# A change to a kernel

A Trainium2 kernel in raw Bass. Each change is traced through the code before it is run; then its result is given, and at the end why.

## The inputs

From the reference program:

~~~python
D_MODEL = 1024
BATCH = 1
SEQ = 256
DEPTH = 2
GRID_W = 64
NA_HEADS = 8
NA_HEAD_DIM = 64
NA_WIDTH = NA_HEADS * NA_HEAD_DIM
NA_KH_MAX = 8
NA_KW = 16
FN_GROUPS = 8
FN_GROUP_DIM = 64
FN_WIDTH = FN_GROUPS * FN_GROUP_DIM
LRU_BLOCKS = 8
LRU_BLOCK_DIM = 64
LRU_WIDTH = LRU_BLOCKS * LRU_BLOCK_DIM
LRU_C = 8.0
CONV_W = 4
CONV_PAD_LEFT = 2
N_BRANCH = 3
BRANCH_WIDTH = 512
SPLITS = [NA_WIDTH, 2 * NA_WIDTH, 3 * NA_WIDTH, 3 * NA_WIDTH + FN_WIDTH,
          3 * NA_WIDTH + FN_WIDTH + LRU_WIDTH, 3 * NA_WIDTH + FN_WIDTH + 2 * LRU_WIDTH]
IN_COLS = 3 * NA_WIDTH + FN_WIDTH + 2 * LRU_WIDTH + N_BRANCH * D_MODEL
D_FF = 3 * D_MODEL
N_EXPERTS = 8
TOP_K = 2
D_FF_EXPERT = D_FF // TOP_K
N_DENSE = (DEPTH + 1) // 2
N_MOE = DEPTH // 2
RMS_EPS = 1e-6
kernel_name = 'hybrid_na_fnet_rglru_moe_encoder'
_drawn_inputs = setup_inputs
def setup_inputs(seed: int = 0) -> dict:
    key = jax.random.key(seed)
    ks = jax.random.split(key, 24)
    f32 = jnp.float32
    def nrm(kk, shape, scale):
        return jax.random.normal(kk, shape, f32) * scale
    a_c = jax.random.uniform(ks[11], (DEPTH, 2, LRU_WIDTH), f32, 0.9, 0.999)
    a_base = a_c ** (1.0 / LRU_C)
    lru_lambda = jnp.log(a_base) - jnp.log1p(-a_base)
    return {
        'x': nrm(ks[0], (BATCH, SEQ, D_MODEL), 1.0),
        'norm_mix_g': 1.0 + nrm(ks[1], (DEPTH, D_MODEL), 0.02),
        'w_in': nrm(ks[2], (DEPTH, D_MODEL, IN_COLS), D_MODEL ** -0.5),
        'b_in': nrm(ks[3], (DEPTH, IN_COLS), 0.02),
        'na_rpb': nrm(ks[4], (DEPTH, NA_HEADS, 2 * NA_KH_MAX - 1, 2 * NA_KW - 1), 0.02),
        'conv_w': nrm(ks[5], (DEPTH, CONV_W, LRU_WIDTH), CONV_W ** -0.5),
        'conv_b': nrm(ks[6], (DEPTH, LRU_WIDTH), 0.02),
        'lru_wa': nrm(ks[7], (DEPTH, 2, LRU_BLOCKS, LRU_BLOCK_DIM, LRU_BLOCK_DIM), LRU_BLOCK_DIM ** -0.5),
        'lru_ba': nrm(ks[8], (DEPTH, 2, LRU_WIDTH), 0.02),
        'lru_wx': nrm(ks[9], (DEPTH, 2, LRU_BLOCKS, LRU_BLOCK_DIM, LRU_BLOCK_DIM), LRU_BLOCK_DIM ** -0.5),
        'lru_bx': nrm(ks[10], (DEPTH, 2, LRU_WIDTH), 0.02),
        'lru_lambda': lru_lambda,
        'w_branch': nrm(ks[12], (DEPTH, N_BRANCH, BRANCH_WIDTH, D_MODEL), BRANCH_WIDTH ** -0.5),
        'w_out': nrm(ks[13], (DEPTH, D_MODEL, D_MODEL), D_MODEL ** -0.5),
        'norm_ffn_g': 1.0 + nrm(ks[14], (DEPTH, D_MODEL), 0.02),
        'ffn_w_gu': nrm(ks[15], (N_DENSE, D_MODEL, 2 * D_FF), D_MODEL ** -0.5),
        'ffn_w_down': nrm(ks[16], (N_DENSE, D_FF, D_MODEL), D_FF ** -0.5),
        'router_w': nrm(ks[17], (N_MOE, D_MODEL, N_EXPERTS), D_MODEL ** -0.5),
        'moe_w_gu': nrm(ks[18], (N_MOE, N_EXPERTS, D_MODEL, 2 * D_FF_EXPERT), D_MODEL ** -0.5),
        'moe_w_down': nrm(ks[19], (N_MOE, N_EXPERTS, D_FF_EXPERT, D_MODEL), D_FF_EXPERT ** -0.5),
        'final_g': 1.0 + nrm(ks[20], (D_MODEL,), 0.02),
    }
def setup_inputs(seed=0):
    import zlib
    import numpy as np
    out = dict(_drawn_inputs(seed))
    spreads = {}
    factors = {'na_rpb': 14.599, 'lru_ba': 26.001, 'lru_bx': 7.631, 'final_g': 8.692}
    for name, (base, spread) in spreads.items():
        noise = np.random.default_rng([zlib.crc32(name.encode()), seed]).standard_normal(out[name].shape)
        drawn = base * np.exp(spread * noise) if base else spread * noise
        out[name] = __import__('jax').numpy.asarray(drawn.astype(out[name].dtype))
    for name, factor in factors.items():
        out[name] = (out[name] * factor).astype(out[name].dtype)
    return out
~~~

## The kernel

This version passes the check below. Parts that the changes do not touch are left out, as marked.

~~~python
import math
from contextlib import ExitStack
import numpy as np
import concourse.bass as bass
from concourse import mybir
F32 = mybir.dt.float32
F32R = mybir.dt.float32r
U32 = mybir.dt.uint32
I32 = mybir.dt.int32
ALU = mybir.AluOpType
ACT = mybir.ActivationFunctionType
AX_X = mybir.AxisListType.X
GELU_C = math.sqrt(2 / math.pi)
P = 128
SEQ, D = 256, 1024
TT = SEQ // P
KC = D // P
GRID_W = 64
ROWS = SEQ // GRID_W
HEADS, HD = 8, 64
KH_MAX, KW = 8, 16
BR = 512
BC = BR // P
IN_COLS = 3 * BR + BR + 2 * BR + 3 * D
D_FF = 3 * D
E, FE = 8, D_FF // 2
SCALE = HD ** -0.5
# ... lines 28 to 32 left out
RH = 4
CUT, CUT_MOE = 512, 704
AHEAD = RH - 1
UF, UX, Q, K, V, UG = 3, 4, 0, 1, 2, 5
GROUPS = [UF, UX, Q, K, V, UG] + list(range(6, 12))
GATE0 = 6
U_IN = 4 * len(GROUPS)
BRANCHES = [(dg, k) for dg in range(2) for k in (1, 2, 0)]
U_BR = 2 * len(BRANCHES)
U_OUT = KC
U_MIX = U_IN + U_BR + U_OUT
FF_STEPS = D_FF // 512
U_FF = 12 * FF_STEPS
FE_STEPS = FE // 512
U_EX = 12 * FE_STEPS
BASE_MIX = [0, U_MIX + U_FF]
BASE_FF = U_MIX
# ... lines 50 to 83 left out
def build(nc, x, norm_mix_g, w_in, b_in, rpb, conv_w, conv_b, lru_wa, lru_ba, lru_wx, lru_bx,
          lru_lambda, w_branch, w_out, norm_ffn_g, ffn_w_gu, ffn_w_down, router_w, moe_w_gu,
          moe_w_down, final_g, consts, out):
    with ExitStack() as ctx:
        def sb(name, shape, dt=F32):
            return ctx.enter_context(nc.sbuf_tensor(name, shape, dt))
        def sem(name):
            return ctx.enter_context(nc.semaphore(name))
# ... lines 92 to 95 left out
        xh = sb("xh", [P, KC, SEQ], F32R)
        xl = sb("xl", [P, KC, SEQ], F32R)
        yh = sb("yh", [P, 3 * BC, SEQ], F32R)
        yl = sb("yl", [P, 3 * BC, SEQ], F32R)
        gates = sb("gates", [P, 3 * KC, SEQ])
        gflat = gates[:, :, :].rearrange("p c s -> p (c s)")
# ... lines 102 to 107 stand in the diff
        q_t = sb("q_t", [P, BC, SEQ])
        k_t = sb("k_t", [P, BC, SEQ])
        v_t = sb("v_t", [P, TT, BR])
# ... lines 111 to 115 left out
        row = sb("row", [P, D])
        p_t = sb("p_t", [P, 2, SEQ])
        pt_t = sb("pt_t", [P, 2, SEQ])
        cst = sb("cst", [P, C_COLS])
        col = sb("col", [P, 192])
        col2 = sb("col2", [P, 120])
# ... lines 122 to 129 stand in the diff
        cnt_i = sb("cnt_i", [P, 2], I32)
        eps_t = sb("eps_t", [P, 1])
        ps = ctx.enter_context(nc.psum_tensor("ps", [P, 8, 512], F32))
        ux_in = ux_t[:, :, 2:2 + SEQ]
        cflat = conv_t[:, :, :].rearrange("p c s -> p (c s)")
        ident = cst[:, C_ID:C_ID + P]
        tri = cst[:, C_TRI:C_TRI + P]
        ones = cst[:, C_ONE:C_ONE + P]
# ... lines 138 to 142 left out
        O_LAM = O_BX + 4 * BC
        N_COL = O_LAM + 4 * BC
# ... lines 145 to 150 stand in the diff
        oh1 = small[:, 48:64].rearrange("p (t e) -> p t e", t=TT)
        oh2 = small[:, 64:80].rearrange("p (t e) -> p t e", t=TT)
        mask = small[:, 80:104].rearrange("p (t e) -> p t e", t=TT)
        comb = small[:, 104:128].rearrange("p (t e) -> p t e", t=TT)
        pos = small[:, 128:152].rearrange("p (t e) -> p t e", t=TT)
        wtop = small[:, 152:168].rearrange("p (t e) -> p t e", t=TT)
        cnt = small[:, 168:176]
        cmax = small[:, 176:177]
# ... lines 159 to 164 left out
        yhf = yh[:, :, :].rearrange("p c s -> p (c s)")
        ylf = yl[:, :, :].rearrange("p c s -> p (c s)")
        xhf = xh[:, :, :].rearrange("p c s -> p (c s)")
        xlf = xl[:, :, :].rearrange("p c s -> p (c s)")
        raw_full = [sem(f"raw_full{i}") for i in range(RAW)]
        hi_done, lo_dve, lo_pool, unit_used = sem("hi_done"), sem("lo_dve"), sem("lo_pool"), sem("unit_used")
# ... lines 171 to 179 stand in the diff
            sem("conv_ok"), sem("lru_ps"), sem("lru_tanh"), sem("lru_dec"), sem("mult_in"), sem("mult_ok"), sem("scanned"))
        gelu_in, gelu_t, yc_ok, yc_h, yc_l = sem("gelu_in"), sem("gelu_t"), sem("yc_ok"), sem("yc_h"), sem("yc_l")
        s_ps, s_max, p_exp, p_norm, pt_ps, pt_ok, av_ps, ya_h, ya_l = (
# ... lines 183 to 194 stand in the diff
        def group_end(l, n):
            return BASE_MIX[l] + (4 * (n + 1) if n < len(GROUPS) else U_IN + 2 * (n + 1 - len(GROUPS)))
# ... lines 197 to 304 left out
        def _(pool):
            def lo(base, k, i=0, per=0):
                u = base + k
                cut = CUT_MOE if base >= BASE_MOE else CUT
                pool.wait_ge(hi_done, i * per + (u + 1))
                pool.tensor_tensor(w_lo[:, u % RH, cut:], raw[:, u % RAW, cut:],
                                   w_hi[:, u % RH, cut:].bitcast(F32), ALU.subtract).then_inc(lo_pool, 1)
            def load_row(src, offset, read=None, count=0):
                if read is not None:
                    pool.wait_ge(read, count)
                pool.dma_start(row[:, :], bass.AP(src.tensor, offset, [[0, P], [1, D]])).then_inc(row_in, 16)
            def mask_tables(l, hp):
# ... lines 317 to 319 left out
                pool.tensor_tensor(bias_t[:, n * hp:n * hp + n, :], bias_t[:, n * hp:n * hp + n, :], m,
                                   ALU.add).then_inc(bias_ok, 1)
# ... lines 322 to 328 stand in the diff
                        load_row(norm_ffn_g, l * D, evac_d, evacs(DVE_EVACS, l, GROUPS.index(V)))
                    lo(BASE_MIX[l], k)
# ... lines 331 to 337 stand in the diff
                for k in range(4):
                    lo(BASE_FF + U_FF - 4, k)
# ... lines 340 to 343 left out
            load_row(norm_mix_g, 0)
            pool.memset(ux_t[:, :, :], 0.0).then_inc(zeroed, 1)
            pool.wait_ge(const_in, 16)
# ... lines 347 to 353 stand in the diff
            with pool.If(most > FIRST_SLOTS):
                experts(1)
        @block.scalar
        def _(act):
            links = [0]
            def link(ins):
                links[0] += 1
                ins.then_inc(act_link, 1)
                act.wait_ge(act_link, links[0])
            def hi(base, k, i=0, per=0):
                u = base + k
                act.wait_ge(raw_full[u % RAW], 16 * (per // RAW) * i + 16 * (u // RAW + 1))
                if u >= RH:
# ... lines 367 to 390 stand in the diff
                norm_hi(2 * l)
                for k in range(U_MIX):
                    if k + AHEAD < U_MIX:
                        hi(B, k + AHEAD)
                    n = k // 4 - 1
                    if k <= U_IN and k % 4 == 0 and n >= 0 and ACT_EVACS[n]:
# ... lines 397 to 400 left out
                        if g == Q:
                            for m in range(2):
                                i = act.activation(q_t[:, m, :], ps[:, b0, SEQ * m:SEQ * m + SEQ], ACT.Identity,
                                                   scale=SCALE, bias=col2[:, O_BQ + 4 * l + m:O_BQ + 4 * l + m + 1])
# ... lines 405 to 480 left out
                    for dg in range(2):
                        if k == U_IN + 6 * (dg + 1) + 1:
                            for b in range(2):
                                act.wait_ge(merged, 4 * l + 2 * dg + b + 1)
                                at = 1024 * dg + 512 * b
                                act.activation(xhf[:, at:at + 512], gflat[:, at:at + 512],
                                               ACT.Copy, scale=0.5).then_inc(mh_ok, 1)
            def step_hi(n, dst, i=0, per=0):
                act.wait_ge(prod_ok, i * per + n)
# ... lines 490 to 498 stand in the diff
                    if n > 1:
                        act.wait_ge(prod_ok, i + (n - 1))
# ... lines 501 to 514 left out
                for k in range(4):
                    hi(B + U_FF - 4, k)
                    if k == 1:
                        act.wait_ge(unit_used, B + U_FF - 4)
                        step_hi(FF_STEPS, yhf[:, 0:1024])
            def experts(p):
                B = BASE_MOE + p * E * U_EX
                ff = E * FE_STEPS
                def silu(e, s):
# ... lines 524 to 529 stand in the diff
                        act.activation(xg_h[:, 512 * b:512 * b + 512], ps[:, 6 + b, :], ACT.Copy).then_inc(xgh_ok, 1)
                def rows_hi(n, e):
                    act.wait_ge(unit_used, e * U_EX + (B + (E * U_EX if n % (E + 1) == 0 else 0)))
                    for b in range(2):
                        ins = act.activation(ys_h[:, 512 * b:512 * b + 512], ps[:, 4 + b, :], ACT.Copy,
                                             scale=slot_w)
                        ins.then_inc(ysh_ok, 1)
                def product_hi(e, s):
                    act.wait_ge(at_ps, e * FE_STEPS + at_count(p, s))
# ... lines 539 to 548 stand in the diff
                    for k in range(AHEAD):
                        hi(B, k, e, U_EX)
                    rows_hi((E + 1) * p + 1, e)
                    for k in range(AHEAD, U_EX):
# ... lines 553 to 559 left out
                        if k == 16 + AHEAD:
                            act.wait_ge(gt_ps, e + (E * p + 1))
                            act.activation(gt_t[:, :, :].rearrange("p t s -> p (t s)"), ps[:, 6, 0:2 * P], ACT.Copy)\
                               .then_inc(gt_ok, 1)
                            act.activation(slot_w, ps[:, 6, 2 * P:2 * P + 1], ACT.Copy).then_inc(gt_ok, 1)
                        if k == 20 + AHEAD:
# ... lines 566 to 571 stand in the diff
                rows_hi((E + 1) * (p + 1), 0)
# ... lines 573 to 595 stand in the diff
            def link(ins):
                links[0] += 1
                ins.then_inc(dve_link, 1)
                dve.wait_ge(dve_link, links[0])
            def lo(base, k, i=0, per=0):
                u = base + k
                cut = CUT_MOE if base >= BASE_MOE else CUT
                dve.wait_ge(hi_done, i * per + (u + 1))
# ... lines 604 to 632 stand in the diff
                        lo(B, k + AHEAD)
                    n = k // 4 - 1
                    if k <= U_IN and k % 4 == 0 and n >= 0 and DVE_EVACS[n]:
                        g = GROUPS[n]
                        dve.wait_ge(unit_used, group_end(l, n))
                        b0 = 2 * (n % 2)
                        bc = l * NB + 4 * g
                        if g in (UF, V):
                            dve.wait_ge(row_in, 16 * (3 * l + 2))
                            for t in range(TT):
                                dst = uf_t[:, BR * t:BR * t + BR] if g == UF else v_t[:, t, :]
# ... lines 644 to 768 left out
                    if U_IN < k <= U_IN + U_BR and (k - U_IN) % 2 == 0:
# ... lines 770 to 779 left out
                        if nb % 3 == 2:
# ... lines 781 to 786 left out
                            for b in range(2):
                                at = 1024 * dg + 512 * b
                                dve.tensor_tensor(gflat[:, at:at + 512], gflat[:, at:at + 512],
                                                  gflat[:, 2048 + at:2048 + at + 512], ALU.add).then_inc(merged, 1)
                    for dg in range(2):
                        if k == U_IN + 6 * (dg + 1) + 1:
                            for b in range(2):
                                dve.wait_ge(mh_ok, 4 * l + 2 * dg + b + 1)
                                at = 1024 * dg + 512 * b
# ... lines 796 to 803 stand in the diff
                if n > 1:
# ... lines 805 to 809 left out
            def step_lo(n, at, width, i=0, per=0):
                dve.wait_ge(ah_ok, i * per + n)
                dve.tensor_tensor(ylf[:, at:at + width], prod_t[:, 0:width], yhf[:, at:at + width].bitcast(F32),
                                  ALU.subtract).then_inc(al_ok, 1)
# ... lines 814 to 821 stand in the diff
                with dve.Fori(0, FF_STEPS - 1) as i:
                    for k in range(12):
                        lo(B + 8, k, i, 12)
# ... lines 825 to 828 left out
                for k in range(4):
                    lo(B + U_FF - 4, k)
                    if k == 0:
# ... lines 832 to 839 stand in the diff
                                            pos[:, t, bass.ds(e, 1)] if not isinstance(e, int) else pos[:, t, e:e + 1],
                                            mask[:, t, bass.ds(e, 1)] if not isinstance(e, int) else mask[:, t, e:e + 1],
                                            ALU.is_equal, ALU.mult)
                ins.then_inc(g_ok, 1)
            def experts(p):
                B = BASE_MOE + p * E * U_EX
                def product_rows(s, e):
# ... lines 847 to 851 left out
                    dve.tensor_tensor(prod_t[:, 0:512], ps[:, 2 * (s % 2) + 1, :], silu_t[:, 0:512],
                                      ALU.mult).then_inc(prod_ok, 1)
                def product_lo(s, e):
                    dve.wait_ge(ah_ok, e * FE_STEPS + ff_count(p, 0, s))
# ... lines 856 to 861 stand in the diff
                        dve.tensor_tensor(xg_l[:, 512 * b:512 * b + 512], ps[:, 6 + b, :],
                                          xg_h[:, 512 * b:512 * b + 512].bitcast(F32), ALU.subtract).then_inc(xgl_ok, 1)
                def rows_lo(n, e):
                    for b in range(2):
                        dve.wait_ge(ysh_ok, e * 2 + (2 * (n - 1) + b + 1))
                        dve.scalar_tensor_tensor(out=ys_l[:, 512 * b:512 * b + 512], in0=ps[:, 4 + b, :], scalar=slot_w,
                                                 in1=ys_h[:, 512 * b:512 * b + 512].bitcast(F32), op0=ALU.mult,
                                                 op1=ALU.subtract).then_inc(ysl_ok, 1)
                def scatter_add(n, e):
                    for q in range(4):
                        t, half = q // 2, q % 2
                        dve.wait_ge(sc_ps, e * 4 + (4 * (n - 1) + q + 1))
# ... lines 874 to 886 stand in the diff
                        lo(B, k, e, U_EX)
                    rows_lo((E + 1) * p + 1, e)
                    for k in range(AHEAD, U_EX):
# ... lines 890 to 898 left out
                        if k == 23:
                            dve.wait_ge(gt_ps, e + (E * p + 1))
                            build_g(p, e + 1)
# ... lines 902 to 907 stand in the diff
                rows_lo((E + 1) * (p + 1), 0)
# ... lines 909 to 932 stand in the diff
                link(dve.tensor_tensor(wtop[:, :, 5:6], wtop[:, :, 4:5], wtop[:, :, 2:3], ALU.mult))
                for t in range(TT):
                    i = dve.tensor_scalar(comb[:, t, 0:E], oh1[:, t, :], wtop[:, t, 4:5], None, ALU.mult)
                link(i)
# ... lines 937 to 949 stand in the diff
            dve.tensor_copy(col[:, 0:2 * NB], ps[:, 0, 0:2 * NB])
# ... lines 951 to 967 left out
            link(dve.scalar_tensor_tensor(out=lam_w[:, 4, :], in0=lam_w[:, 4, :], scalar=1.0, in1=lam_w[:, 2, :],
                                          op0=ALU.add, op1=ALU.mult))
# ... lines 970 to 989 stand in the diff
            mm = pe.matmul
            def mm3(dst, ah, al, bh, bl, first, last):
                mm(dst, ah, bh, start=first, stop=False, skip_group_check=True)
                mm(dst, ah, bl, start=False, stop=False, skip_group_check=True)
                return mm(dst, al, bh, start=False, stop=last, skip_group_check=True)
# ... lines 995 to 1012 left out
            def unit_tokens(base, k, r, banks, i=0, per=0):
                wh, wl = split(base, k, i, per)
                for kk in range(2):
                    for t in range(TT):
                        c = 2 * r + kk
                        ins = mm3(ps[:, banks + t, :], xh[:, c, P * t:P * t + P], xl[:, c, P * t:P * t + P],
                                  wh[:, 512 * kk:512 * kk + 512], wl[:, 512 * kk:512 * kk + 512],
                                  first=(c == 0), last=(c == KC - 1))
                ins.then_inc(unit_used, 1)
            def unit_wide(base, k, a_h, a_l, tiles, first, last, i=0, per=0):
                wh, wl = split(base, k, i, per)
                for t in range(tiles):
                    for half in range(2):
# ... lines 1026 to 1037 stand in the diff
                            ins.then_inc(xt_ps, 1)
            def mixer(l):
                B = BASE_MIX[l]
                norm(2 * l)
                for k in range(U_MIX):
# ... lines 1043 to 1119 left out
                    elif k < U_IN + U_BR:
# ... lines 1121 to 1129 left out
                        unit_columns(B, k, r, 2 * (n % 2), (yhf[:, 1024 * br:1024 * br + 1024], ylf[:, 1024 * br:1024 * br + 1024]),
                                     SEQ, last=BC - 1)
                    else:
# ... lines 1133 to 1139 stand in the diff
                def gate_up(B, n, i=0, per=0):
                    for k in range(8):
                        if k < 4 and n == 1:
                            pe.wait_ge(xl_ok, 4 + k + 1)
                        if n > 1 and k == 0:
                            pe.wait_ge(silu_ok, i + (n - 1))
                        if n > 1 and k == 4:
                            pe.wait_ge(prod_ok, i + (n - 1))
                        unit_columns(B, k, k % 4, 2 * (k // 4), (xhf, xlf), SEQ, i, per, last=KC - 1)
# ... lines 1149 to 1155 left out
                with pe.Fori(0, FF_STEPS - 2) as i:
                    gate_up(B + 20, 3, i, 12)
                    down(B + 28, 2, False, False, i, 12)
# ... lines 1159 to 1170 stand in the diff
                pe.wait_ge(ysl_ok, e * 2 + 2 * n)
                for q in range(4):
                    t, half = q // 2, q % 2
                    dst = ps[:, (2, 3, 6, 7)[q], :]
                    mm(dst, gt_t[:, t, :], ys_h[:, 512 * half:512 * half + 512], start=True, stop=False)
# ... lines 1176 to 1200 stand in the diff
                            pe.wait_ge(prod_ok, e * FE_STEPS + (ff_count(p, 0, 0) - 1))
                            pe.wait_ge(xgl_ok, e * 2 + 2 * (n0 + 1))
                        if s == 1 and k == 0:
                            pe.wait_ge(sc_add, e * 4 + (4 * n0 + 2))
                        if s == 2 and k == 0:
                            pe.wait_ge(prod_ok, e * FE_STEPS + ff_count(p, 0, 0))
                        wh, wl = split(B, k0 + k, e, U_EX)
                        for kk in range(2):
                            c = 2 * (k % 4) + kk
                            ins = mm3(ps[:, 2 * (s % 2) + k // 4, :], xg_h[:, P * c:P * c + P], xg_l[:, P * c:P * c + P],
                                      wh[:, 512 * kk:512 * kk + 512], wl[:, 512 * kk:512 * kk + 512],
                                      first=(c == 0), last=(c == KC - 1))
                        ins.then_inc(unit_used, 1)
# ... lines 1214 to 1226 left out
                with pe.Fori(0, E) as e:
# ... lines 1228 to 1232 left out
                    pe.wait_ge(sc_add, e * 4 + 4 * (n0 + 1))
                    for t in range(TT):
                        pe.transpose(ps[:, 6, P * t:P * t + P], g_t[:, t, :].bitcast(F32), ident)
                    for t in range(TT):
                        ins = mm(ps[:, 6, 2 * P:2 * P + 1], g_t[:, t, :].bitcast(F32), comb[:, t, bass.ds(e, 1)],
                                 start=(t == 0), stop=(t == TT - 1))
# ... lines 1239 to 1247 stand in the diff
                scatter(n0 + E + 1, 0)
            pe.wait_ge(const_in, 16)
# ... lines 1250 to 1252 left out
            pe.transpose(ps[:, 1, 0:n], rows_in[0:n, 1, :], ident[0:n, 0:n]).then_inc(vec_t, 1)
# ... lines 1254 to 1285 left out
~~~

## The check

Each version is built for the chip and then run in the instruction-level simulator with its race detector on. The run must end, and the outputs must be finite and agree with the reference within bounds. A version can fail by a data race, a semaphore race, a deadlock, NaN or inf, wrong values, a read of memory that it has not written, or a refusal by the build. The simulator fills memory that was never written with NaN and refuses most reads of bytes that still belong to an earlier tile. The race detector takes semaphore waits and drains, with what follows from them, as order. Queue order serves between TensorE's matmuls and transposes, except in the row-tile case below; on another engine it does not order a compute instruction's write after an earlier compute instruction's read, whatever the distance. It also counts as data races, when nothing orders them, two engines on one PSUM bank and 32-partition quadrant, reads included; two matmuls from different row tiles of one tiling mode into one bank and quadrant; and two Pool instructions in which different Q7 cores both read or both write the same 16 partitions, the cores being counted from each operand's start partition. A wait on an engine's compute instruction covers its earlier compute instructions. Most reads of SBUF or PSUM bytes last written under another tensor's name are refused, padding included.

## Change 1, to the kernel above

~~~diff
--- before.py
+++ after.py
@@ -102,6 +102,8 @@
         hn = gflat[:, 0:TT * D].rearrange("p (t d) -> p t d", t=TT)
         junk = gflat[:, TT * D:2 * TT * D].rearrange("p (t d) -> p t d", t=TT)
         rows_in = gflat[:, 5 * D:5 * D + 2 * P].rearrange("p (a b) -> p a b", a=2)
+        xrow = gflat[:, 2 * D:3 * D]
+        xt_full = gflat[:, 4 * D:6 * D]
         silu_t = gflat[:, 3 * D:4 * D]
         prod_t = gflat[:, 4 * D:5 * D]
         bias_t = sb("bias_t", [P, HEADS * BT_SLOTS, GRID_W])
@@ -122,8 +124,6 @@
         small = sb("small", [P, 192])
         wlru = sb("wlru", [P, 2, 2, BC, HD])
         rw = sb("rw", [P, KC, E])
-        rwh = sb("rwh", [P, KC, E], F32R)
-        rwl = sb("rwl", [P, KC, E], F32R)
         g_t = sb("g_t", [P, TT, P], F32R)
         gt_t = sb("gt_t", [P, TT, P], F32R)
         idx = sb("idx", [P, TT, 8], U32)
@@ -145,6 +145,7 @@
         O_SP, O_NSP, O_HBA, O_HBX, O_BQ, O_GB = 0, 16, 32, 48, 64, 72
         lam_w = small[:, 96:192].rearrange("p (a b) -> p a b", a=6)
         ss, rms, rinv = small[:, 0:2], small[:, 2:4], small[:, 4:6]
+        table_in = small[:, 6:7]
         smax, nmax, rsum, rrec = small[:, 8:10], small[:, 10:12], small[:, 12:14], small[:, 14:16]
         logit = small[:, 16:32].rearrange("p (t e) -> p t e", t=TT)
         top8 = small[:, 32:48].rearrange("p (t e) -> p t e", t=TT)
@@ -171,9 +172,9 @@
         x_in, const_in, vec_in, rw_in = sem("x_in"), sem("const_in"), sem("vec_in"), sem("rw_in")
         bias_in, wlru_in, row_in = sem("bias_in"), sem("wlru_in"), sem("row_in")
         vec_t, col_ok, lam_act, col2_ok, zeroed = sem("vec_t"), sem("col_ok"), sem("lam_act"), sem("col2_ok"), sem("zeroed")
-        rwh_ok, eps_ok, bias_ok = sem("rwh_ok"), sem("eps_ok"), sem("bias_ok")
+        eps_ok, bias_ok = sem("eps_ok"), sem("bias_ok")
         h_ready, squares, rms_ok, normed = sem("h_ready"), sem("squares"), sem("rms_ok"), sem("normed")
-        xt_ps, xh_ok, xl_ok = sem("xt_ps"), sem("xh_ok"), sem("xl_ok")
+        xt_ps, xh_ok, xl_ok, acc_first = sem("xt_ps"), sem("xh_ok"), sem("xl_ok"), sem("acc_first")
         evac_a, evac_d = sem("evac_a"), sem("evac_d")
         f1_ps, ut_a, ut_d, f2_ps, yb_h, yb_l = sem("f1_ps"), sem("ut_a"), sem("ut_d"), sem("f2_ps"), sem("yb_h"), sem("yb_l")
         conv_ok, lru_ps, lru_tanh, lru_dec, mult_in, mult_ok, scanned = (
@@ -183,12 +184,13 @@
             sem("s_ps"), sem("s_max"), sem("p_exp"), sem("p_norm"), sem("pt_ps"), sem("pt_ok"), sem("av_ps"), sem("ya_h"), sem("ya_l"))
         merged, mh_ok, ml_ok = sem("merged"), sem("mh_ok"), sem("ml_ok")
         silu_ok, prod_ok, ah_ok, al_ok, at_ps = sem("silu_ok"), sem("prod_ok"), sem("ah_ok"), sem("al_ok"), sem("at_ps")
-        hnh_ok, hnl_ok, lg_ps, lg_d, w2_ok, mask_ok, pos_ps, cnt_ok = (
-            sem("hnh_ok"), sem("hnl_ok"), sem("lg_ps"), sem("lg_d"), sem("w2_ok"), sem("mask_ok"), sem("pos_ps"), sem("cnt_ok"))
-        g_ok, gth_ps, xgh_ok, xgl_ok, gt_ps, gt_ok, slot_zero, ysh_ok, ysl_ok, sc_ps, sc_add = (
-            sem("g_ok"), sem("gth_ps"), sem("xgh_ok"), sem("xgl_ok"), sem("gt_ps"), sem("gt_ok"), sem("slot_zero"),
+        hnh_ok, hnl_dve, hnl_pool, xt_a, xt_d, lg_ps, lg_row, lg_t, lg_d, w2_ok, mask_ok, comb_ok, pos_ps, cnt_ps, cnt_ok = (
+            sem("hnh_ok"), sem("hnl_dve"), sem("hnl_pool"), sem("xt_a"), sem("xt_d"), sem("lg_ps"), sem("lg_row"), sem("lg_t"), sem("lg_d"), sem("w2_ok"), sem("mask_ok"), sem("comb_ok"), sem("pos_ps"),
+            sem("cnt_ps"), sem("cnt_ok"))
+        g_ok, gr_ps, xr_a, xr_d, gth_ps, xgh_ok, xgl_ok, gt_ps, gt_ok, slot_zero, ysh_ok, ysl_ok, sc_ps, sc_add = (
+            sem("g_ok"), sem("gr_ps"), sem("xr_a"), sem("xr_d"), sem("gth_ps"), sem("xgh_ok"), sem("xgl_ok"), sem("gt_ps"), sem("gt_ok"), sem("slot_zero"),
             sem("ysh_ok"), sem("ysl_ok"), sem("sc_ps"), sem("sc_add"))
-        h_final, out_ok, stored = sem("h_final"), sem("out_ok"), sem("stored")
+        out_ok, stored = sem("out_ok"), sem("stored")
         dve_link, act_link, pool_link = sem("dve_link"), sem("act_link"), sem("pool_link")
         ACT_EVACS = [g not in (UF, V) for g in GROUPS] + [False] * len(BRANCHES)
         DVE_EVACS = [g < GATE0 for g in GROUPS] + [True] * len(BRANCHES)
@@ -322,7 +324,7 @@
             def mixer(l):
                 for k in range(U_MIX):
                     if k == 3:
-                        load_row(b_in, l * IN_COLS + 2 * BR, normed, TT * (2 * l + 1))
+                        load_row(b_in, l * IN_COLS + 2 * BR, normed, 2 * TT * (2 * l + 1))
                     if k in AT_MASK:
                         mask_tables(l, AT_MASK.index(k))
                     if k == 28:
@@ -331,7 +333,7 @@
             def dense():
                 for k in range(8):
                     lo(BASE_FF, k)
-                load_row(norm_mix_g, D, normed, TT * 2)
+                load_row(norm_mix_g, D, normed, 2 * TT * 2)
                 with pool.Fori(0, FF_STEPS - 1) as i:
                     for k in range(12):
                         lo(BASE_FF + 8, k, i, 12)
@@ -347,7 +349,10 @@
             mixer(0)
             dense()
             mixer(1)
-            load_row(final_g, 0, normed, TT * 4)
+            load_row(final_g, 0, normed, 2 * TT * 4)
+            pool.wait_ge(hnh_ok, 1)
+            pool.tensor_tensor(ylf[:, 0:D], gflat[:, 0:D], yhf[:, 0:D].bitcast(F32),
+                               ALU.subtract).then_inc(hnl_pool, 1)
             experts(0)
             pool.wait_ge(cnt_ok, 1)
             most = pool.value_load(cnt_i[0:1, 0:1], min_val=0, max_val=SEQ)
@@ -367,24 +372,27 @@
                     act.wait_ge(unit_used, i * per + (u - RH + 1))
                 act.activation(w_hi[:, u % RH, :], raw[:, u % RAW, :], ACT.Copy).then_inc(hi_done, 1)
             def norm(n):
+                if n == 0:
+                    act.wait_ge(eps_ok, 1)
+                link(act.activation(table_in, eps_t[:, 0:1], ACT.Sqrt))
                 for t in range(TT):
                     if n == 0:
                         act.wait_ge(x_in, 16)
                     else:
                         act.wait_ge(h_ready, TT * (n - 1) + t + 1)
                     act.activation(junk[:, t, :], h[:, t, :], ACT.Square, accum_out=ss[:, t:t + 1]).then_inc(squares, 1)
-                act.wait_ge(squares, TT * (n + 1))
-                act.wait_ge(eps_ok, 1)
-                act.activation(rms, ss, ACT.Sqrt, scale=1.0 / D, bias=eps_t[:, 0:1]).then_inc(rms_ok, 1)
+                    act.wait_ge(squares, TT * n + t + 1)
+                    act.activation(rms[:, t:t + 1], ss[:, t:t + 1], ACT.Sqrt, scale=1.0 / D,
+                                   bias=eps_t[:, 0:1]).then_inc(rms_ok, 1)
             def norm_hi(n):
                 for b in range(4):
                     act.wait_ge(xt_ps, 4 * n + b + 1)
                     act.activation(xhf[:, 512 * b:512 * b + 512], ps[:, 4 + b, :], ACT.Copy).then_inc(xh_ok, 1)
             def mixer(l):
                 B = BASE_MIX[l]
-                norm(2 * l)
                 for k in range(AHEAD):
                     hi(B, k)
+                norm(2 * l)
                 if l == 0:
                     act.wait_ge(col2_ok, 1)
                     act.wait_ge(zeroed, 1)
@@ -490,9 +498,9 @@
                 act.activation(dst, prod_t[:, 0:dst.shape[1]], ACT.Copy).then_inc(ah_ok, 1)
             def dense():
                 B = BASE_FF
-                norm(1)
                 for k in range(AHEAD):
                     hi(B, k)
+                norm(1)
                 norm_hi(1)
                 def silu(n, g_end, i=0):
                     act.wait_ge(unit_used, i * 12 + g_end)
@@ -524,6 +532,9 @@
                     act.wait_ge(unit_used, e * U_EX + (B + (4, 12, 24)[s]))
                     act.wait_ge(prod_ok, e * FE_STEPS + (ff_count(p, 0, s) - 1))
                     act.activation(silu_t[:, 0:512], ps[:, 2 * (s % 2), :], ACT.Silu).then_inc(silu_ok, 1)
+                def gather_rows(n, e):
+                    act.wait_ge(gr_ps, e * 2 + (2 * n + 1))
+                    act.activation(xrow[:, 0:512], ps[:, 6, :], ACT.Copy).then_inc(xr_a, 1)
                 def gather_hi(n, e):
                     for b in range(2):
                         act.wait_ge(gth_ps, e * 2 + (2 * n + b + 1))
@@ -539,10 +550,18 @@
                     o = 2048 + 512 * (s % 2)
                     act.activation(yhf[:, o:o + 512], ps[:, 2 * (s % 2), :], ACT.Copy).then_inc(ah_ok, 1)
                 if p == 0:
-                    act.wait_ge(normed, TT * 4)
-                    act.activation(yhf[:, 0:2 * D], gflat[:, 0:2 * D], ACT.Copy).then_inc(hnh_ok, 1)
+                    for t in range(TT):
+                        act.wait_ge(normed, 2 * (TT * 3 + t + 1))
+                        act.activation(yhf[:, D * t:D * t + D], gflat[:, D * t:D * t + D], ACT.Copy).then_inc(hnh_ok, 1)
+                        if t == 0:
+                            for b in range(2):
+                                act.wait_ge(xt_ps, 4 * 3 + b + 1)
+                                act.activation(xt_full[:, 512 * b:512 * b + 512], ps[:, 4 + b, :],
+                                               ACT.Copy).then_inc(xt_a, 1)
+                    act.activation(table_in, eps_t[:, 0:1], ACT.Exp)
                     act.wait_ge(lg_d, 1)
                     act.activation(wtop[:, :, 2:3], wtop[:, :, 1:2], ACT.Exp).then_inc(w2_ok, 1)
+                gather_rows((E + 1) * p, 0)
                 gather_hi((E + 1) * p, 0)
                 act.wait_ge(slot_zero, p + 1)
                 with act.Fori(0, E) as e:
@@ -566,6 +585,8 @@
                             product_hi(e, 1)
                         if k == 24 + AHEAD:
                             silu(e, 2)
+                        if k == 26 + AHEAD:
+                            gather_rows((E + 1) * p + 1, e)
                         if k == 28 + AHEAD:
                             gather_hi((E + 1) * p + 1, e)
                             product_hi(e, 2)
@@ -573,23 +594,16 @@
             act.wait_ge(col_ok, 1)
             link(act.activation(lam_w[:, 0, :], col[:, O_LAM:O_LAM + 16], ACT.Abs))
             act.activation(lam_w[:, 1, :], lam_w[:, 0, :], ACT.Exp, scale=-1.0).then_inc(lam_act, 1)
-            act.wait_ge(rw_in, 16)
-            act.activation(rwh[:, :, :], rw[:, :, :], ACT.Copy).then_inc(rwh_ok, 1)
             mixer(0)
             dense()
             mixer(1)
             norm(3)
-            norm_hi(3)
             experts(0)
             act.wait_ge(cnt_ok, 1)
             most = act.value_load(cnt_i[0:1, 0:1], min_val=0, max_val=SEQ)
             with act.If(most > FIRST_SLOTS):
                 experts(1)
-            act.wait_ge(h_final, 1)
-            for t in range(TT):
-                act.activation(junk[:, t, :], h[:, t, :], ACT.Square, accum_out=ss[:, t:t + 1]).then_inc(squares, 1)
-            act.wait_ge(squares, TT * 5)
-            act.activation(rms, ss, ACT.Sqrt, scale=1.0 / D, bias=eps_t[:, 0:1]).then_inc(rms_ok, 1)
+            norm(4)
         @block.vector
         def _(dve):
             links = [0]
@@ -604,29 +618,40 @@
                 dve.tensor_tensor(w_lo[:, u % RH, 0:cut], raw[:, u % RAW, 0:cut],
                                   w_hi[:, u % RH, 0:cut].bitcast(F32), ALU.subtract).then_inc(lo_dve, 1)
             def norm(n):
-                dve.wait_ge(rms_ok, n + 1)
-                link(dve.reciprocal(rinv, rms))
-                dve.wait_ge(row_in, 16 * ({0: 0, 1: 2, 2: 3, 3: 5, 4: 6}[n] + 1))
                 for t in range(TT):
-                    ins = dve.scalar_tensor_tensor(out=hn[:, t, :], in0=h[:, t, :], scalar=rinv[:, t:t + 1],
-                                                   in1=row[:, :], op0=ALU.mult, op1=ALU.mult)
-                    ins.then_inc(normed if n < 4 else out_ok, 1)
+                    dve.wait_ge(rms_ok, TT * n + t + 1)
+                    link(dve.reciprocal(rinv[:, t:t + 1], rms[:, t:t + 1]))
+                    if t == 0:
+                        dve.wait_ge(row_in, 16 * ({0: 0, 1: 2, 2: 3, 3: 5, 4: 6}[n] + 1))
+                    for half in range(2):
+                        q = slice(512 * half, 512 * half + 512)
+                        ins = dve.scalar_tensor_tensor(out=hn[:, t, q], in0=h[:, t, q], scalar=rinv[:, t:t + 1],
+                                                       in1=row[:, q], op0=ALU.mult, op1=ALU.mult)
+                        if n < 4:
+                            ins.then_inc(normed, 1)
+                    if n == 4:
+                        ins.then_inc(out_ok, 1)
             def norm_lo(n):
                 for b in range(4):
                     dve.wait_ge(xh_ok, 4 * n + b + 1)
                     dve.tensor_tensor(xlf[:, 512 * b:512 * b + 512], ps[:, 4 + b, :],
                                       xhf[:, 512 * b:512 * b + 512].bitcast(F32), ALU.subtract).then_inc(xl_ok, 1)
-            def add_acc():
+            def add_acc(n, end):
                 for t in range(TT):
+                    if t == 0:
+                        dve.wait_ge(acc_first, n)
+                    else:
+                        dve.wait_ge(unit_used, end)
                     for half in range(2):
                         ins = dve.tensor_tensor(h[:, t, 512 * half:512 * half + 512], ps[:, 4 + 2 * t + half, :],
                                                 h[:, t, 512 * half:512 * half + 512], ALU.add)
                     ins.then_inc(h_ready, 1)
             def mixer(l):
                 B = BASE_MIX[l]
+                if l == 0:
+                    for k in range(AHEAD):
+                        lo(B, k)
                 norm(2 * l)
-                for k in range(AHEAD):
-                    lo(B, k)
                 norm_lo(2 * l)
                 for k in range(U_MIX):
                     if k + AHEAD < U_MIX:
@@ -796,8 +821,10 @@
                                 dve.scalar_tensor_tensor(out=xlf[:, at:at + 512], in0=gflat[:, at:at + 512], scalar=0.5,
                                                          in1=xhf[:, at:at + 512].bitcast(F32), op0=ALU.mult,
                                                          op1=ALU.subtract).then_inc(ml_ok, 1)
-                dve.wait_ge(unit_used, B + U_MIX)
-                add_acc()
+                if l == 0:
+                    for k in range(AHEAD):
+                        lo(BASE_FF, k)
+                add_acc(2 * l + 1, B + U_MIX)
             def product(n, width, b_u, u_end, i=0, per=0, units=0):
                 dve.wait_ge(unit_used, i * units + u_end)
                 dve.wait_ge(silu_ok, i * per + n)
@@ -814,8 +841,6 @@
             def dense():
                 B = BASE_FF
                 norm(1)
-                for k in range(AHEAD):
-                    lo(B, k)
                 norm_lo(1)
                 for k in range(AHEAD, 8):
                     lo(B, k)
@@ -832,8 +857,9 @@
                         product(FF_STEPS, 1024, 2, B + U_FF - 4)
                     if k == 2:
                         step_lo(FF_STEPS, 0, 1024)
-                dve.wait_ge(unit_used, B + U_FF)
-                add_acc()
+                for k in range(AHEAD):
+                    lo(BASE_MIX[1], k)
+                add_acc(2, B + U_FF)
             def build_g(p, e):
                 for t in range(TT):
                     ins = dve.tensor_scalar(g_t[:, t, :], cst[:, C_IOTA + P * p:C_IOTA + P * p + P],
@@ -856,6 +882,9 @@
                     o = 2048 + 512 * (s % 2)
                     dve.tensor_tensor(ylf[:, o:o + 512], ps[:, 2 * (s % 2), :], yhf[:, o:o + 512].bitcast(F32),
                                       ALU.subtract).then_inc(al_ok, 1)
+                def gather_rows(n, e):
+                    dve.wait_ge(gr_ps, e * 2 + (2 * n + 2))
+                    dve.tensor_copy(xrow[:, 512:1024], ps[:, 7, :]).then_inc(xr_d, 1)
                 def gather_lo(n, e):
                     for b in range(2):
                         dve.wait_ge(xgh_ok, e * 2 + (2 * n + b + 1))
@@ -874,13 +903,20 @@
                         dve.tensor_tensor(h[:, t, 512 * half:512 * half + 512], ps[:, (2, 3, 6, 7)[q], :],
                                           h[:, t, 512 * half:512 * half + 512], ALU.add).then_inc(sc_add, 1)
                 if p == 0:
-                    dve.wait_ge(hnh_ok, 1)
-                    dve.tensor_tensor(ylf[:, 0:2 * D], gflat[:, 0:2 * D], yhf[:, 0:2 * D].bitcast(F32),
-                                      ALU.subtract).then_inc(hnl_ok, 1)
+                    for b in range(2):
+                        dve.wait_ge(xt_ps, 4 * 3 + 2 + b + 1)
+                        dve.tensor_copy(xt_full[:, 1024 + 512 * b:1024 + 512 * b + 512], ps[:, 6 + b, :])\
+                            .then_inc(xt_d, 1)
+                    link(dve.memset(gt_t[:, :, :].bitcast(F32), 0.0))
+                    dve.wait_ge(hnh_ok, 2)
+                    dve.tensor_tensor(ylf[:, D:2 * D], gflat[:, D:2 * D], yhf[:, D:2 * D].bitcast(F32),
+                                      ALU.subtract).then_inc(hnl_dve, 1)
                     route()
-                    link(dve.memset(gt_t[:, :, :].bitcast(F32), 0.0))
+                build_g(p, 0)
+                if p == 0:
+                    route_weights()
                 dve.memset(slot_w, 0.0).then_inc(slot_zero, 1)
-                build_g(p, 0)
+                gather_rows((E + 1) * p, 0)
                 gather_lo((E + 1) * p, 0)
                 with dve.Fori(0, E) as e:
                     for k in range(AHEAD):
@@ -902,6 +938,7 @@
                             product_lo(1, e)
                         if k == 30:
                             product_rows(2, e)
+                            gather_rows((E + 1) * p + 1, e)
                         if k == 31:
                             gather_lo((E + 1) * p + 1, e)
                             product_lo(2, e)
@@ -909,24 +946,28 @@
                 scatter_add((E + 1) * (p + 1), 0)
                 dve.wait_ge(sc_add, 4 * (E + 1) * (p + 1))
             def route():
+                link(dve.memset(small[:, 80:152], 0.0))
                 dve.wait_ge(lg_ps, 1)
-                link(dve.memset(small[:, 80:152], 0.0))
-                for t in range(TT):
-                    i = dve.tensor_copy(logit[:, t, :], ps[:, 4 + t, 0:E])
-                link(i)
+                dve.tensor_copy(p_t[0:E, 0, :], ps[0:E, 0, 0:SEQ]).then_inc(lg_row, 1)
+                dve.wait_ge(lg_t, 1)
+                link(dve.tensor_copy(logit, ps[:, 1, 0:TT * E].rearrange("p (t e) -> p t e", t=TT)))
                 for t in range(TT):
                     i = dve.max(top8[:, t, :], logit[:, t, :])
                 link(i)
                 for t in range(TT):
                     i = dve.max_index(idx[:, t, :], top8[:, t, :], logit[:, t, :])
                 link(i)
-                dve.tensor_tensor(wtop[:, :, 1:2], top8[:, :, 1:2], top8[:, :, 0:1], ALU.subtract).then_inc(lg_d, 1)
                 link(dve.tensor_copy(idxf[:, :, 0:2], idx[:, :, 0:2]))
                 for t in range(TT):
                     for j, oh in enumerate((oh1, oh2)):
                         i = dve.tensor_scalar(oh[:, t, :], cst[:, C_I8:C_I8 + E], idxf[:, t, j:j + 1], None,
                                               ALU.is_equal)
                 link(i)
+                dve.tensor_tensor(mask[:, :, 0:E], oh1, oh2, ALU.add).then_inc(mask_ok, 1)
+                dve.tensor_tensor(wtop[:, :, 1:2], top8[:, :, 1:2], top8[:, :, 0:1], ALU.subtract).then_inc(lg_d, 1)
+                dve.wait_ge(pos_ps, 1)
+                link(dve.tensor_copy(pos[:, :, 0:E], ps[:, 1, 64:64 + TT * E].rearrange("p (t e) -> p t e", t=TT)))
+            def route_weights():
                 dve.wait_ge(w2_ok, 1)
                 link(dve.tensor_scalar(wtop[:, :, 3:4], wtop[:, :, 2:3], 1.0, None, ALU.add))
                 link(dve.reciprocal(wtop[:, :, 4:5], wtop[:, :, 3:4]))
@@ -937,13 +978,9 @@
                 for t in range(TT):
                     i = dve.scalar_tensor_tensor(out=comb[:, t, 0:E], in0=oh2[:, t, :], scalar=wtop[:, t, 5:6],
                                                  in1=comb[:, t, 0:E], op0=ALU.mult, op1=ALU.add)
-                link(i)
-                dve.tensor_tensor(mask[:, :, 0:E], oh1, oh2, ALU.add).then_inc(mask_ok, 1)
-                dve.wait_ge(pos_ps, 1)
-                for t in range(TT):
-                    i = dve.tensor_copy(pos[:, t, 0:E], ps[:, 6, 16 * t:16 * t + E])
-                link(i)
-                link(dve.tensor_reduce(cmax, ps[:, 6, 32:32 + E], AX_X, ALU.max))
+                i.then_inc(comb_ok, 1)
+                dve.wait_ge(cnt_ps, 1)
+                link(dve.tensor_reduce(cmax, ps[:, 1, 32:32 + E], AX_X, ALU.max))
                 dve.tensor_copy(cnt_i[:, 0:1], cmax).then_inc(cnt_ok, 1)
             dve.memset(eps_t[:, :], EPS).then_inc(eps_ok, 1)
             dve.wait_ge(vec_t, 1)
@@ -970,20 +1007,17 @@
             link(dve.scalar_tensor_tensor(out=lam_w[:, 4, :], in0=lam_w[:, 4, :], scalar=2.0, in1=lam_w[:, 5, :],
                                           op0=ALU.mult, op1=ALU.add))
             dve.tensor_scalar(col2[:, O_SP:O_SP + 16], lam_w[:, 4, :], 4.0, None, ALU.mult)
-            dve.wait_ge(rwh_ok, 1)
-            link(dve.tensor_scalar(col2[:, O_NSP:O_NSP + 16], lam_w[:, 4, :], -4.0, None, ALU.mult))
-            dve.tensor_tensor(rwl[:, :, :], rw[:, :, :], rwh[:, :, :].bitcast(F32), ALU.subtract).then_inc(col2_ok, 1)
+            dve.tensor_scalar(col2[:, O_NSP:O_NSP + 16], lam_w[:, 4, :], -4.0, None, ALU.mult).then_inc(col2_ok, 1)
             mixer(0)
             dense()
             mixer(1)
             norm(3)
-            norm_lo(3)
             experts(0)
             dve.wait_ge(cnt_ok, 1)
             most = dve.value_load(cnt_i[0:1, 0:1], min_val=0, max_val=SEQ)
             with dve.If(most > FIRST_SLOTS):
                 experts(1)
-            dve.memset(cmax, 0.0).then_inc(h_final, 1)
+            dve.memset(cmax, 0.0).then_inc(h_ready, TT)
             norm(4)
         @block.tensor
         def _(pe):
@@ -1026,12 +1060,14 @@
                         ins = mm3(ps[:, 4 + 2 * t + half, :], a_h[:, P * t:P * t + P], a_l[:, P * t:P * t + P],
                                   wh[:, 512 * half:512 * half + 512], wl[:, 512 * half:512 * half + 512],
                                   first=first, last=last)
+                    if last and t < tiles - 1:
+                        ins.then_inc(acc_first, 1)
                 ins.then_inc(unit_used, 1)
-                return ins
             def norm(n):
                 for t in range(TT):
-                    pe.wait_ge(normed, TT * n + t + 1)
                     for c in range(KC):
+                        if c % (KC // 2) == 0:
+                            pe.wait_ge(normed, 2 * (TT * n + t) + c // (KC // 2) + 1)
                         at = SEQ * (c % 2) + P * t
                         ins = pe.transpose(ps[:, 4 + c // 2, at:at + P], hn[:, t, P * c:P * c + P], ident)
                         if t == TT - 1 and c % 2:
@@ -1133,7 +1169,7 @@
                         r = k - U_IN - U_BR
                         if r % 2 == 0:
                             pe.wait_ge(ml_ok, 4 * l + r // 2 + 1)
-                        ins = unit_wide(B, k, xh[:, r, :], xl[:, r, :], TT, r == 0, r == U_OUT - 1)
+                        unit_wide(B, k, xh[:, r, :], xl[:, r, :], TT, r == 0, r == U_OUT - 1)
             def dense():
                 B = BASE_FF
                 norm(1)
@@ -1159,12 +1195,17 @@
                 down(B + U_FF - 4, FF_STEPS, False, True)
             def gather(n, e):
                 pe.wait_ge(g_ok, e + n)
+                for half in range(2):
+                    for t in range(TT):
+                        o = D * t + 512 * half
+                        mm(ps[:, 6 + half, :], g_t[:, t, :], yhf[:, o:o + 512], start=(t == 0), stop=False)
+                        ins = mm(ps[:, 6 + half, :], g_t[:, t, :], ylf[:, o:o + 512], start=False, stop=(t == TT - 1))
+                    ins.then_inc(gr_ps, 1)
+            def turn_rows(n, e):
+                pe.wait_ge(xr_a, e + n)
+                pe.wait_ge(xr_d, e + n)
                 for c in range(KC):
-                    dst = ps[:, 6 + c // 4, P * (c % 4):P * (c % 4) + P]
-                    for t in range(TT):
-                        o = D * t + P * c
-                        mm(dst, yhf[:, o:o + P], g_t[:, t, :], start=(t == 0), stop=False)
-                        ins = mm(dst, ylf[:, o:o + P], g_t[:, t, :], start=False, stop=(t == TT - 1))
+                    ins = pe.transpose(ps[:, 6 + c // 4, P * (c % 4):P * (c % 4) + P], xrow[:, P * c:P * c + P], ident)
                     if c % 4 == 3:
                         ins.then_inc(gth_ps, 1)
             def scatter(n, e):
@@ -1176,25 +1217,33 @@
                     mm(dst, gt_t[:, t, :], ys_l[:, 512 * half:512 * half + 512], start=False,
                        stop=True).then_inc(sc_ps, 1)
             def route():
-                pe.wait_ge(xl_ok, 16)
+                pe.wait_ge(rw_in, 16)
+                for c in range(KC):
+                    if c % 2 == 0:
+                        pe.wait_ge(xt_a if c < KC // 2 else xt_d, (c % (KC // 2)) // 2 + 1)
+                    ins = mm(ps[0:E, 0, 0:SEQ], rw[:, c, :], xt_full[:, SEQ * c:SEQ * c + SEQ],
+                             start=(c == 0), stop=(c == KC - 1))
+                ins.then_inc(lg_ps, 1)
+                pe.wait_ge(lg_row, 1)
                 for t in range(TT):
-                    for c in range(KC):
-                        ins = mm3(ps[:, 4 + t, 0:E], xh[:, c, P * t:P * t + P], xl[:, c, P * t:P * t + P],
-                                  rwh[:, c, :], rwl[:, c, :], first=(c == 0), last=(c == KC - 1))
-                ins.then_inc(lg_ps, 1)
+                    ins = pe.transpose(ps[:, 1, E * t:E * t + E], p_t[0:E, 0, P * t:P * t + P], ident[0:E, 0:E])
+                ins.then_inc(lg_t, 1)
                 pe.wait_ge(mask_ok, 1)
-                mm(ps[:, 6, 0:E], tri, mask[:, 0, 0:E], start=True, stop=True)
-                mm(ps[:, 6, 16:16 + E], tri, mask[:, 1, 0:E], start=True, stop=False)
-                mm(ps[:, 6, 16:16 + E], ones, mask[:, 0, 0:E], start=False, stop=True)
-                mm(ps[:, 6, 32:32 + E], ones, mask[:, 0, 0:E], start=True, stop=False)
-                mm(ps[:, 6, 32:32 + E], ones, mask[:, 1, 0:E], start=False, stop=True).then_inc(pos_ps, 1)
+                mm(ps[:, 1, 64:64 + E], tri, mask[:, 0, 0:E], start=True, stop=True)
+                mm(ps[:, 1, 64 + E:64 + 2 * E], tri, mask[:, 1, 0:E], start=True, stop=False)
+                mm(ps[:, 1, 64 + E:64 + 2 * E], ones, mask[:, 0, 0:E], start=False, stop=True).then_inc(pos_ps, 1)
+                mm(ps[:, 1, 32:32 + E], ones, mask[:, 0, 0:E], start=True, stop=False)
+                mm(ps[:, 1, 32:32 + E], ones, mask[:, 1, 0:E], start=False, stop=True).then_inc(cnt_ps, 1)
             def experts(p):
                 B = BASE_MOE + p * E * U_EX
                 n0 = (E + 1) * p
                 if p == 0:
-                    pe.wait_ge(hnh_ok, 1)
-                    pe.wait_ge(hnl_ok, 1)
+                    pe.wait_ge(hnl_dve, 1)
+                    pe.wait_ge(hnl_pool, 1)
                 gather(n0 + 1, 0)
+                turn_rows(n0 + 1, 0)
+                pe.wait_ge(comb_ok, 1)
+                pe.wait_ge(cnt_ok, 1)
                 def gate_up(k0, s, e, ks=range(8)):
                     for k in ks:
                         if s == 0 and k == 0:
@@ -1239,9 +1288,11 @@
                     ins.then_inc(gt_ps, 1)
                     down(16, 0, e)
                     turn_product(1, e)
-                    gate_up(20, 2, e)
+                    gate_up(20, 2, e, range(6))
                     pe.wait_ge(gt_ok, e * 2 + 2 * (E * p + 1))
                     gather(n0 + 2, e)
+                    gate_up(20, 2, e, range(6, 8))
+                    turn_rows(n0 + 2, e)
                     turn_product(2, e)
                     down(28, 1, e)
                     down(32, 2, e)
~~~

### Trace

1. Hunks in order.
- Aliases: `xrow` = gflat[2D:3D], `xt_full` = gflat[4D:6D]; `rwh`, `rwl` dropped; `table_in` = small[6:7].
- Semaphores: `acc_first`, `hnl_dve`, `hnl_pool`, `xt_a`, `xt_d`, `lg_row`, `lg_t`, `comb_ok`, `cnt_ps`, `gr_ps`, `xr_a`, `xr_d` added; `rwh_ok`, `hnl_ok`, `h_final` dropped.
- Pool: `normed` thresholds doubled; the subtraction for ylf[0:D] added.
- ACT: table preload, per-tile rms, `hi` before `norm`, `gather_rows`, split `hnh_ok`, copies of banks 4 and 5 into `xt_full`.
- DVE: half-row norm, `add_acc(n, end)`, early `lo` calls, `gather_rows`, copies of banks 6 and 7, `route` split into `route` and `route_weights`; final `h_ready` by TT.
- PE: `acc_first` in `unit_wide`, half-row norm waits, gather by rows into banks 6 and 7 followed by `turn_rows`, router in fp32 through banks 0 and 1, `pos_ps` and `cnt_ps` split, third `gate_up` cut in two.

2. Aliases. `gates` holds 24*256 = 6144 columns = 6D, so `xt_full` ends exactly at the tensor's end. All the views carry the name `gates`. `xrow` lies over `junk` tile 0 and does not meet `silu_t` (3D:4D). `prod_t` (4D:5D) lies over the first half of `xt_full`; `product_rows` waits on units that PE issues after the router has read it. No clash.

3. Norm counts. DVE adds two to `normed` per tile, four per norm. PE waits `2 * (TT * n + t) + c // (KC // 2) + 1`: n=0 gives 1,2,3,4 and n=3 gives 13..16. Pool waits 4, 8, 12, 16. ACT in `experts` waits 14 and 16. `rms_ok` rises once per tile and is awaited at `TT * n + t + 1`. `squares` likewise. For n=4, ACT waits `h_ready` 7 and 8: three `add_acc` calls give 6, and the memset's `then_inc(h_ready, TT)` gives 8. The Trainium skill speaks of compute increments of 1 without stating a refusal of 2, so this stays a small build risk. `out_ok` still rises once per tile, after both halves.

4. Does the per-tile `add_acc` touch banks PE is still writing? In `unit_wide`, t=0 writes banks 4 and 5 and then raises `acc_first`; t=1 writes 6 and 7. DVE reads 4 and 5 after `dve.wait_ge(acc_first, n)` and 6 and 7 after `unit_used` reaches `end`. The PSUM page allows two engines on different banks. The arguments of `down`, which decide when `last` is set in dense, are left out.

5. Early `lo` calls. `lo(BASE_FF, k)` for k=0..2 waits for `hi_done`, and ACT issues those `hi` calls before `norm(1)`. Its `hi` for u = BASE_FF+2 waits for `unit_used` = BASE_FF-1, which needs units already fed by DVE and Pool. The deepest one therefore does not depend on `add_acc`. The same holds at the dense tail for `BASE_MIX[1]`. No cycle shows.

6. `table_in`. The Sqrt write is linked; the Exp write follows it, and norm(4)'s Sqrt follows `w2_ok` to DVE to `h_ready`, which orders the two. `eps_t` is awaited at n=0 before its first read.

7. Router input. ACT waits `xt_ps` 13 and 14 and copies banks 4 and 5; DVE waits 15 and 16 and copies banks 6 and 7. PE raises each count after the bank's t=1 transpose, so a copy of bank 4 runs beside PE writing bank 5 and on: different banks. In `route`, PE waits `xt_a` 1 and 2 at c=0 and 2, and `xt_d` 1 and 2 at c=4 and 6. The product `rw[:, c, :]` by [128, 256] lands as [8, 256] in bank 0: legal shape, 256 columns of 512. `rw_in` 16 covers the load of `rw`.

8. Router transposes. DVE copies bank 0 to `p_t[0:E, 0, :]` and raises `lg_row`; PE waits and transposes two [8, 128] pieces into bank 1, columns 0:16, raising `lg_t`. DVE then copies `ps[:, 1, 0:TT * E]` to `logit` with a link. PE's next write of bank 1 waits for `mask_ok`, which DVE raises after that copy. Ordered up to here.

9. Bank 1 after `mask_ok`. PE issues, with no wait between:
   - `mm(ps[:, 1, 64:64 + E], tri, mask[:, 0, 0:E], ...)`
   - two matmuls into columns 72:80, the second with `.then_inc(pos_ps, 1)`
   - `mm(ps[:, 1, 32:32 + E], ones, mask[:, 0, 0:E], start=True, ...)`
   - `mm(ps[:, 1, 32:32 + E], ones, mask[:, 1, 0:E], ...).then_inc(cnt_ps, 1)`

   DVE does `dve.wait_ge(pos_ps, 1)` and then copies `ps[:, 1, 64:64 + TT * E]` to `pos`. Question: is that copy ordered against the last two matmuls? `pos_ps` covers only the first three. DVE waits for `cnt_ps` only later, in `route_weights`. PE waits for nothing that DVE raises after the copy before issuing the count matmuls; its next waits, `hnl_dve`, `hnl_pool` and `g_ok`, come after `route`.

10. Do disjoint columns save it? DVE reads 64:80 and PE writes 32:40, both in the 512 columns of bank 1 and on all 128 partitions, so all four quadrants. The PSUM page states that two engines on one bank and quadrant collide even at different columns, and must be kept apart by bank and quadrant. The check counts the pair as a data race. The removed code raised `pos_ps` on the last count matmul, so its one wait covered all five; the split loses that cover.

11. Remaining places. `has_written`: the third group's `start=True` clears bits, not data, and the earlier groups are finished by then, so the values stand. `gather` fills bank 6 for ACT (`gr_ps` 2n+1) and bank 7 for DVE (2n+2); at n=0, e=0 these are 1 and 2. `turn_rows` waits for both `xr_a` and `xr_d` before transposing into the same banks. The next `gather_rows` overwrites `xrow` after a `gr_ps` that PE raises behind the earlier transposes.

12. Deadlock in the expert loop. ACT's `gather_rows` at k=29 needs units up to 25; DVE's at k=30 follows `product_rows(2, e)`, which waits for units up to 27, and PE reaches that through `range(6, 8)` before `turn_rows`. At the start, `route_weights` needs `cnt_ps` from PE's `route` and `w2_ok` from ACT, both raised before PE can stall on `xr_d`. No cycle. `hnl_pool` and `hnl_dve` cover the two halves of `ylf[:, 0:2 * D]`.

13. Weighing. The one firm fault is step 9: PE's count matmuls into bank 1 beside DVE's read of `pos` from bank 1, unordered on every schedule. The step of 2 on `h_ready` and the unseen `down` arguments are only possible troubles. The forecast is a data race, as a PSUM bank conflict in the router.

Verdict before the run: it fails with a data race (chance of passing: 6 in 100).

### Result

The version failed with a data race.

~~~text
PsumBankConflict: PSUM bank conflict (core 0): DVE READ(ps) and the earlier PE WRITE(ps) both use PSUM bank 1, partitions 0-31, and nothing orders them: the earlier instruction is PE instruction #4657 and engine DVE is only synchronized with PE instructions through #4655.
Prior Instruction I-10034 :  PE Matmult out=[dt.float32@ps_set+544:[[4096, 128], [1, 8]]] in=[dt.float32@small_set+92:[[192, 128], [1, 8]], dt.float32@cst_set+256:[[1992, 128], [1, 128]]] start_tensor_calc=False stop_tensor_calc=True tile_size=(128, 128) tile_position=(0, 0)  update:S[cnt_ps]++1
Current Instruction I-4832 : DVE TensorCopy wait:S[pos_ps]>=1 out=[dt.float32@small_set+128:[[192, 128], [12, 2], [1, 8]]] in=[dt.float32@ps_set+576:[[4096, 128], [1, 16]]]  update:S[dve_link]++1
~~~

## Trying a fix

Step 9 found it: `ps_set+544` is bank 1's column 32, written by PE #4657, and `ps_set+576` is column 64, which the DVE copy reads after `pos_ps`, counted through #4655. Bank 0, already copied out before `lg_row`, can take the counts and preserve the split.

~~~diff
--- before.py
+++ after.py
@@ -981,5 +981,5 @@
                 i.then_inc(comb_ok, 1)
                 dve.wait_ge(cnt_ps, 1)
-                link(dve.tensor_reduce(cmax, ps[:, 1, 32:32 + E], AX_X, ALU.max))
+                link(dve.tensor_reduce(cmax, ps[:, 0, 32:32 + E], AX_X, ALU.max))
                 dve.tensor_copy(cnt_i[:, 0:1], cmax).then_inc(cnt_ok, 1)
             dve.memset(eps_t[:, :], EPS).then_inc(eps_ok, 1)
@@ -1233,6 +1233,6 @@
                 mm(ps[:, 1, 64 + E:64 + 2 * E], tri, mask[:, 1, 0:E], start=True, stop=False)
                 mm(ps[:, 1, 64 + E:64 + 2 * E], ones, mask[:, 0, 0:E], start=False, stop=True).then_inc(pos_ps, 1)
-                mm(ps[:, 1, 32:32 + E], ones, mask[:, 0, 0:E], start=True, stop=False)
-                mm(ps[:, 1, 32:32 + E], ones, mask[:, 1, 0:E], start=False, stop=True).then_inc(cnt_ps, 1)
+                mm(ps[:, 0, 32:32 + E], ones, mask[:, 0, 0:E], start=True, stop=False)
+                mm(ps[:, 0, 32:32 + E], ones, mask[:, 1, 0:E], start=False, stop=True).then_inc(cnt_ps, 1)
             def experts(p):
                 B = BASE_MOE + p * E * U_EX
~~~

The `pos` copy reads bank 1 while the count matmuls write bank 0. PE's `lg_row` wait orders them after the logit read of bank 0, and DVE's `cnt_ps` wait precedes the count read. PE waits for `cnt_ok` before `gate_up` reuses banks 0 and 1. No semaphore count changes. The main risk is a later fault in the reordered expert gather, which the early stop could have hidden; the printed waits there look complete. Chance of passing: 87 in 100.

The patched version passed the check.

The run confirms that the patch cures the fault: the position copy and the count matmuls now use different banks, and the early `pos_ps` stays. It adds no wait and gives up nothing of the change. The pass tests the patch only with the whole change; no other hunk is proven alone, and the patched version was not run on a chip. No other printed place shows the same slip.

## Why change 1 failed

A wait on a matmul covers that matmul and those before it, not the ones issued afterwards into the same bank. Before the change `pos_ps` rose on the last of the five, so one wait protected both of DVE's reads. By the PSUM page, two engines must be kept apart by bank and quadrant, disjoint columns included. On a chip the same overlap raises `PSUM_COLLISION` and can spoil the read; whether the two meet in time is not run.

The trace in hindsight. The forecast before the first run was right; steps 9 and 10 decided it. Step 6 is false in its reason: "follows `w2_ok` to DVE to `h_ready`". In `norm` the Sqrt into `table_in` is issued before any `h_ready` wait; what orders it after the Exp are `act.wait_ge(slot_zero, p + 1)` and `act.wait_ge(cnt_ok, 1)`, both raised by DVE after it has waited on `w2_ok`.

Step 4 says that the arguments of `down` in dense are left out, and step 13 calls them unseen; two of the calls are printed with theirs, among them the last, `down(B + U_FF - 4, FF_STEPS, False, True)`, and it is the body that is missing. Steps 2 and 12 rest on `product_rows`, whose waits are left out, and step 4 on the body of `down`. The patched version keeps `then_inc(h_ready, TT)` and `down` unchanged, so the doubts on both are settled for this check.

To carry over. When a completion increment is moved to an earlier matmul so a reader can start sooner, list the matmuls still to come and see whether any that nothing orders after the read writes the reader's PSUM bank and quadrant, whatever its columns.
